# A change to a kernel

A Trainium2 kernel in raw Bass. Each change is traced through the code before it is run; then its result is given, and at the end why.

## The inputs

From the reference program:

~~~python
D_MODEL = 1024
BATCH = 1
SEQ = 1024
DEPTH = 1
CTX_LEN = 256
GRID_W = 64
D_MIX = D_MODEL
GLA_WIDTH = D_MIX // 2
CONV_WIDTH = D_MIX // 4
POOL_WIDTH = D_MIX - GLA_WIDTH - CONV_WIDTH
GLA_HEADS = 4
GLA_DV = GLA_WIDTH // GLA_HEADS
GLA_DK = GLA_DV // 2
GLA_KEY_WIDTH = GLA_HEADS * GLA_DK
GATE_RANK = 16
GATE_TAU = 16.0
CHUNK = 64
CONV_K = 3
CONV_HEADS = 4
POOL_WINDOWS = (2, 4, 8, 16)
POOL_GROUP = POOL_WIDTH // len(POOL_WINDOWS)
D_FF = 4 * D_MODEL
N_MOD = 6
EPS = 1e-6
Q_OFF = 0
K_OFF = Q_OFF + GLA_KEY_WIDTH
V_OFF = K_OFF + GLA_KEY_WIDTH
G_OFF = V_OFF + GLA_WIDTH
R_OFF = G_OFF + 2 * GATE_RANK
CB_OFF = R_OFF + GLA_WIDTH
CC_OFF = CB_OFF + CONV_WIDTH
CH_OFF = CC_OFF + CONV_WIDTH
P_OFF = CH_OFF + CONV_WIDTH
IN_COLS = P_OFF + POOL_WIDTH
kernel_name = 'hybrid_gla_conv_pool_dit_trunk'
_drawn_inputs = setup_inputs
def setup_inputs(seed: int = 0) -> dict:
    key = jax.random.key(seed)
    ks = jax.random.split(key, 20)
    f32 = jnp.float32
    nrm = lambda k, shape, s: jax.random.normal(k, shape, f32) * s
    return {
        'x': nrm(ks[0], (BATCH, SEQ, D_MODEL), 1.0),
        'c': nrm(ks[1], (BATCH, D_MODEL), 1.0),
        'ctx': nrm(ks[2], (BATCH, CTX_LEN, D_MODEL), 1.0),
        'c_ctx': nrm(ks[3], (D_MODEL,), 1.0),
        'w_mod': nrm(ks[4], (DEPTH, D_MODEL, N_MOD * D_MODEL), 0.5 * D_MODEL ** -0.5),
        'b_mod': nrm(ks[5], (DEPTH, N_MOD * D_MODEL), 0.02),
        'norm1_w': 1.0 + nrm(ks[6], (DEPTH, D_MODEL), 0.02),
        'norm2_w': 1.0 + nrm(ks[7], (DEPTH, D_MODEL), 0.02),
        'w_in': nrm(ks[8], (DEPTH, D_MODEL, IN_COLS), D_MODEL ** -0.5),
        'gla_gate_w': nrm(ks[9], (DEPTH, 2, GATE_RANK, GLA_KEY_WIDTH), GATE_RANK ** -0.5),
        'gla_gate_b': jax.random.uniform(ks[10], (DEPTH, 2, GLA_KEY_WIDTH), f32, 1.0, 5.0),
        'gla_norm_w': 1.0 + nrm(ks[11], (DEPTH, GLA_DV), 0.02),
        'conv_w': nrm(ks[12], (DEPTH, CONV_K, CONV_WIDTH), CONV_K ** -0.5),
        'pool_w': nrm(ks[13], (DEPTH, len(POOL_WINDOWS), POOL_GROUP, POOL_GROUP), POOL_GROUP ** -0.5),
        'pool_scale': 1.0 + nrm(ks[14], (DEPTH, POOL_WIDTH), 0.02),
        'w_out': nrm(ks[15], (DEPTH, D_MIX, D_MODEL), D_MIX ** -0.5),
        'w_mlp1': nrm(ks[16], (DEPTH, D_MODEL, D_FF), D_MODEL ** -0.5),
        'w_mlp2': nrm(ks[17], (DEPTH, D_FF, D_MODEL), D_FF ** -0.5),
        'final_norm_w': 1.0 + nrm(ks[18], (D_MODEL,), 0.02),
    }
def setup_inputs(seed=0):
    import zlib
    import numpy as np
    out = dict(_drawn_inputs(seed))
    spreads = {}
    factors = {'norm1_w': 6.302,
     'norm2_w': 41.263,
     'gla_gate_w': 2.749,
     'gla_norm_w': 64.0,
     'pool_scale': 64.0,
     'final_norm_w': 8.427,
     'ctx': 5.58,
     'c_ctx': 8.0,
     'gla_gate_b': 3.481}
    for name, (base, spread) in spreads.items():
        noise = np.random.default_rng([zlib.crc32(name.encode()), seed]).standard_normal(out[name].shape)
        drawn = base * np.exp(spread * noise) if base else spread * noise
        out[name] = __import__('jax').numpy.asarray(drawn.astype(out[name].dtype))
    for name, factor in factors.items():
        out[name] = (out[name] * factor).astype(out[name].dtype)
    return out
~~~

## The kernel

This version passes the check below. Parts that the changes do not touch are left out, as marked.

~~~python
from contextlib import ExitStack
import concourse.bass as bass
from concourse import mybir
F32 = mybir.dt.float32
F32R = mybir.dt.float32r
U8 = mybir.dt.uint8
U32 = mybir.dt.uint32
ALU = mybir.AluOpType
ACT = mybir.ActivationFunctionType
P = 128
D = 1024
KT = D // P
# ... lines 13 to 15 left out
HALF = 512
# ... lines 17 to 29 left out
KIB = 1024
LINE = 256
# ... lines 32 to 46 left out
PARTS = ((ACC_A, 0, 0, True), (ACC_C, 1, 1, True), (ACC_A, 0, 1, False), (ACC_C, 0, 1, False),
# ... lines 48 to 99 left out
MODS_EARLY, MODS_LATE = (0, 2), (1, 3)
IN_GATES = ((0, 1), (2, 3), (4, 5), (6, 7))
MOD_SLOT = {34 + 4 * _i: KT + _i for _i in range(KT)}
NLATE = 2 * KT
for _g, _q in enumerate((36, 68)):
    put(_q // 8, _q % 8, "md", _g)
for _jobs in PLAN.values():
    _jobs.sort(key=lambda job: (job[0] != "O"))
MIX_ORDER = [0, 1, 6, 7, 4, 2, 3, 5]
GROUPS = 4
ROWS = 32 * GROUPS
FILL = (10, 2)
LOW_AT = 3
H_ORDER = (4, 5, 6, 7, 0, 1, 2, 3)
OUT_DVE = (6, 6)
OUT_POOL = tuple(KT - _n for _n in OUT_DVE)
OUT_ORDER = ((0, 1, 2, 6, 3, 7, 4, 5), (0, 1, 2, 3, 6, 4, 7, 5))
BANKED = ("vt", "kt", "kc", "cs", "u", "A", "ns", "pl", "md")
SMALL = [(_name, _j) for _j in range(KT) for _name in ("rows", "turn")]
for _t in range(NPROJ):
    for _s in range(KT):
        SMALL += [job for job in PLAN.get((_t, _s), ()) if job[0] in BANKED]
S_OF = {job: s for s, job in enumerate(SMALL)}
COLS = {}
_at = 0
for _name, _w in (("cc", 2 * KT), ("bmod", 6 * KT), ("n1", KT), ("n2", KT), ("fw", KT), ("gb", 4),
                  ("gnw", 1), ("cw", 6), ("ps", 2), ("eps", 1), ("one", 1),
                  ("ident", P), ("ones", P), ("inv", 2 * SEG), ("maskf", P), ("maskb", P), ("pw", 2 * P)):
    COLS[_name] = (_at, _at + _w)
    _at += _w
NSMALL = _at
NFIRST = COLS["inv"][0]
# ... lines 132 to 138 stand in the diff
            start = cursor[0]
            cursor[0] += (nbytes + 31) // 32 * 32
            assert cursor[0] <= nc.sbuf_usable_end, cursor
            return start
        raw_at, w_hi_at, w_lo_at = area(8 * KIB), area(8 * KIB), area(8 * KIB)
        raw = at("raw", [P, 2, KT, P], F32, raw_at)
        w_hi = at("w_hi", [P, 2, KT, P], F32R, w_hi_at)
        w_lo = at("w_lo", [P, 2, KT, P], F32R, w_lo_at)
        HA = area(64 * KIB)
# ... lines 148 to 159 stand in the diff
        def one_col(name, i, rows=slice(0, P)):
# ... lines 161 to 169 stand in the diff
        wg_parts = at("wg_parts", [P, KT, 4 * RANK], F32R, STATE)
        PM = area(NSEG * PADW)
        pmask = at("pmask", [P, NSEG, PADW], U8, PM)
        wg = at("wg", [P, KT, 32], F32, PM)
        EARLY = area(4 * KIB)
        gw = at("gw", [P, HEADS, P], F32, EARLY)
        gw_parts = at("gw_parts", [P, HEADS, P], F32R, EARLY)
        gmask = at("gmask", [P, NA], U8, EARLY + 2 * KIB)
        a_f = at("a_f", [P, 4, P], F32, EARLY)
        a_b = at("a_b", [P, 4, P], F32, EARLY + 2 * KIB)
        VCT1 = area(2 * KIB)
        vct1 = at("vct1", [P, HEADS * DV], F32, VCT1)
        a_sum = at("a_sum", [P, 4, P], F32, VCT1)
        ZB = area(16 * KIB)
        ZC = area(16 * KIB)
        ZA = area(16 * KIB)
        ZD = area(8 * KIB)
        ZE = area(16 * KIB)
# ... lines 188 to 194 stand in the diff
        squares_c = at("squares_c", [P, KT, NC], F32, ZT + 8 * KIB)
        rs1 = at("rs1", [P, NA], F32, ZF)
# ... lines 197 to 202 stand in the diff
        vtok = at("vtok", [P, TT, HEADS * DV], F32, ZC)
        ku = at("ku", [P, HEADS, N], F32, ZA)
        t1 = at("t1", [P, NA], F32, ZD)
        ktok = at("ktok", [P, 2, TT, P], F32, ZD)
        vtmp = at("vtmp", [P, NA], F32, ZE)
        mbuf = at("mbuf", [P, 2, N], F32, ZE + 8 * KIB)
        vct0 = at("vct0", [P, HEADS * DV], F32, ZE + 5 * KIB)
        ypool = at("ypool", [P, 2, N], F32, ZE)
        yconv = at("yconv", [P, 2, N], F32, ZE + 8 * KIB)
# ... lines 212 to 228 left out
        X = at("X", [P, KT, N], F32, ZB)
        h_hi = [at("h_hi0", [P, KT, HALF], F32R, ZA + 16 * KIB), at("h_hi1", [P, KT, HALF], F32R, HA)]
        h_lo = [at("h_lo0", [P, KT, HALF], F32R, ZB), at("h_lo1", [P, KT, HALF], F32R, HA + 16 * KIB)]
        SUM_AT = {1: HA + 32 * KIB, 2: HA + 48 * KIB, 4: ZA, 6: ZB + 16 * KIB}
# ... lines 233 to 235 left out
        assert nc.sbuf_usable_end - ZG >= 10 * KIB
# ... lines 237 to 240 left out
        hid = [at("hid0", [P, 2, N], F32, ZG), at("hid1", [P, 2, N], F32, w_lo_at)]
        part_sum = at("part_sum", [P, 2, 2, P], F32, ZG + 8 * KIB)
        held = at("held", [P, KP, P], F32, ZG + 8 * KIB)
        sqx = at("sqx", [P, KT, N], F32, HA + 32 * KIB)
        LATE = ZB - 12 * KIB
        assert LATE >= SMALL_AT + NFIRST * 4
        macc_late = at("macc_late", [P, 2, N], F32, LATE + 4 * KIB)
        t_tmp = at("t_tmp", [P, 2, HALF], F32, w_hi_at + 4 * KIB)
# ... lines 249 to 252 left out
        STAGE_AT = {0: w_hi_at, 3: HA, 5: HA + 4 * KIB, 1: HA + 16 * KIB, 2: HA + 20 * KIB, 4: ZA + 40 * KIB, 6: ZA + 44 * KIB}
        stage = [at(f"stage{n}", [P, 2, HALF], F32R, STAGE_AT[n]) for n in range(NPART)]
        T_EVEN = ((ZA, ZA + 4 * KIB), (ZA + 8 * KIB, ZA + 12 * KIB), (HA + 8 * KIB, HA + 12 * KIB),
                  (HA + 24 * KIB, HA + 28 * KIB), (ZB + 16 * KIB, ZB + 20 * KIB), (ZB + 24 * KIB, ZB + 28 * KIB),
                  (w_lo_at, w_lo_at + 4 * KIB))
        T_LAST = {0: HA + 48 * KIB, 3: HA + 52 * KIB, 1: HA + 56 * KIB, 5: HA + 60 * KIB, 2: HA + 32 * KIB,
                  4: HA + 36 * KIB, 6: HA + 40 * KIB}
# ... lines 260 to 262 left out
        XR_AT = {0: ZA + 16 * KIB, 1: ZA + 20 * KIB, 2: ZB, 3: ZB + 4 * KIB, 4: ZA + 24 * KIB, 5: ZA + 28 * KIB,
                 6: ZB + 8 * KIB, 7: ZB + 12 * KIB}
        XR = [at(f"XR{m}", [P, N], F32, XR_AT[m]) for m in range(KT)]
        RAW_AT = (ZA + 56 * KIB, raw_at)
# ... lines 267 to 271 left out
        main = ctx.enter_context(nc.psum_tensor("main", [P, 2, N], F32))
        ob = ctx.enter_context(nc.psum_tensor("ob", [P, N], F32))
        sm = ctx.enter_context(nc.psum_tensor("sm", [P, 2, HALF], F32))
        def sem(name):
            return ctx.enter_context(nc.semaphore(name))
        small_in_done = sem("small_loaded")
# ... lines 278 to 299 left out
        small_free = [sem("small_free0"), sem("small_free1")]
# ... lines 301 to 326 left out
        mods_late = sem("mods_late")
# ... lines 328 to 409 left out
        def small_freed(s):
            return small_free[s % 2], s // 2 + 1
# ... lines 412 to 471 left out
        def _(sp):
            sp.dma_start(small[:, 0:NFIRST], small_in[:, 0:NFIRST]).then_inc(small_in_done, 16)
# ... lines 474 to 481 left out
            def load_mod(n):
                if n >= 2:
                    sp.wait_ge(mod_taken, n - 1)
                sp.dma_start(mbuf[:, n % 2, :], wm2[MODS_EARLY[n // KT], n % KT]).then_inc(mbuf_loaded[n % 2], 16)
# ... lines 486 to 495 left out
            sp.dma_start(small[:, NFIRST:NSMALL], small_in[:, NFIRST:NSMALL]).then_inc(masks_loaded, 16)
# ... lines 497 to 508 left out
            def load_late(i):
                if i >= 4:
                    sp.wait_ge(late_taken, i - 3)
                sp.dma_start(mbuf_late[:, i % 4, :], wm2[MODS_LATE[i % 2], i // 2]).then_inc(late_loaded[i % 4], 16)
# ... lines 513 to 530 left out
            def load_w1(pair, b, stream):
                for row in range(2):
                    sp.dma_start(raw1[b][:, row, :, :].rearrange("p k c -> p (k c)"),
                                 wstream[bass.ds(stream + row, 1)].rearrange("a p c -> p (a c)")).then_inc(w1_loaded[b], 16)
# ... lines 535 to 627 left out
        def _(pool):
# ... lines 629 to 635 left out
            link(pool.tensor_scalar(hi, wg[:, :, :], 1.0, None, ALU.mult))
            pool.tensor_tensor(lo, wg[:, :, :], hi.bitcast(F32), ALU.subtract).then_inc(wg_split, 1)
            def split(b, n, linked):
                pool.tensor_tensor(w_hi[:, b, :, :], raw[:, b, :, :], ones.unsqueeze(1).broadcast_to([P, KT, P]),
                                   ALU.mult).then_inc(linked, 1)
# ... lines 641 to 643 left out
            def backward_states(h):
# ... lines 645 to 648 left out
                for q in range(NCH - 1):
# ... lines 650 to 652 left out
                    pool.tensor_tensor(scaled_state[DK:P, :], tst[DK:P, h % 2, c, :], decay[DK:P, h, c:c + 1].broadcast_to([DK, DV]),
                                       ALU.mult).then_inc(states_scaled, 1)
# ... lines 655 to 657 left out
            for t in range(NPROJ):
# ... lines 659 to 667 left out
                if t >= 2 and PROJ[t - 2] in ("P0", "P1"):
# ... lines 669 to 672 left out
                    a = COLS["inv"][0] + i * SEG
                    link(pool.tensor_tensor(y, y, small[:, a:a + SEG].unsqueeze(1).broadcast_to([P, NSEG, SEG]), ALU.mult))
# ... lines 675 to 746 left out
            for n, half in enumerate((1, 0)):
                cols = slice(half * HALF, (half + 1) * HALF)
                pool.wait_ge(rs3_copied, n + 1)
                for k in range(OUT_DVE[n], KT):
                    pool.tensor_tensor(XR[k][:, cols], XR[k][:, cols], rs2[:, cols], ALU.mult).then_inc(out_scaled, 1)
        @block.tensor
        def _(pe):
            def of_a(k):
                return a_hi[:, k, :], a_lo[:, k, :]
            def product(bank, slot, parts, order=range(KT), ready=None, after=None):
                for n, k in enumerate(order):
# ... lines 758 to 761 left out
                    for w, x, begin, end in ((w_hi, h, first, False), (w_hi, l, False, False), (w_lo, h, False, last)):
                        for half in range(2):
                            ins = pe.matmul(main[:, bank, half * HALF:(half + 1) * HALF], w[:, slot, k, :],
# ... lines 765 to 768 left out
            def half_product(bank, slot, parts, half, order=range(KT), ready=None, within=None, beside=None):
                for n, k in enumerate(order):
# ... lines 771 to 777 left out
                    for w, x, begin, end in ((w_hi, h, n == 0, False), (w_hi, l, False, False),
                                             (w_lo, h, False, n == KT - 1)):
                        ins = pe.matmul(main[:, bank, half * HALF:(half + 1) * HALF], w[:, slot, k, :],
                                        x[:, half * HALF:(half + 1) * HALF], start=begin, stop=end)
                return ins
            def squares_summed(acc_made, nth, s_out, half):
                pe.wait_ge(acc_made, KT + half)
                cols = slice(half * HALF, (half + 1) * HALF)
                pe.matmul(sm[:, half, :], ones, acc2[:, cols], start=True, stop=False)
                pe.wait_ge(sq_last, 2 * nth + half + 1)
                pe.matmul(sm[:, half, :], ones, sq2[:, cols], start=False, stop=True).then_inc(s_out, 1)
            def context_product(t, m):
                dst = ob[:, (m % 2) * HALF:(m % 2) * HALF + NC]
# ... lines 791 to 799 left out
            def modulation_rows(j):
# ... lines 801 to 804 left out
                for k in range(KT):
                    g = k % GROUPS
                    ins = pe.matmul(sm[32 * g:32 * g + 32, s % 2, 0:2 * P], silu_wide[:, k, :], wmod[j][:, k, :],
                                    start=(k < GROUPS), stop=(k >= KT - GROUPS))
                ins.then_inc(small_done, 1)
            def modulation_turned(j):
                s = S_OF[("turn", j)]
                if s >= 2:
                    pe.wait_ge(*small_freed(s - 2))
                pe.wait_ge(*small_freed(S_OF[("rows", j)]))
                for q in range(2):
                    ins = pe.matmul(sm[:, s % 2, 2 * q:2 * q + 2], mrow[:, j % 2, q * P:(q + 1) * P], fold[0:ROWS, :],
                                    start=True, stop=True)
                ins.then_inc(small_done, 1)
            def keep_busy(count):
                for _ in range(count):
                    pe.matmul(main[:, 0, 0:NFIRST], ones, small[:, 0:NFIRST], start=True, stop=True)
            pe.wait_ge(small_in_done, 16)
            keep_busy(FILL[0])
            pe.wait_ge(c_ready, 1)
            def sums_of(squares, halves, first, last):
                for half in halves:
                    ins = pe.matmul(main[:, 1, half * HALF:(half + 1) * HALF], ones, squares[:, half * HALF:(half + 1) * HALF],
                                    start=first, stop=last)
                return ins
            pe.wait_ge(squares_c_added, 2)
            for q in range(2):
                ins = pe.matmul(ob[:, HALF:HALF + NC], ones, squares_c[:, q, :], start=q == 0, stop=q == 1)
# ... lines 833 to 842 left out
            keep_busy(FILL[1])
# ... lines 844 to 848 left out
            def v_to_tokens(h, i):
# ... lines 850 to 853 left out
                for q in range(4 if i < 2 else 2):
                    ins = pe.transpose(sm[:, b, q * P:(q + 1) * P], vtmp[:, (4 * i + q) * P:(4 * i + q + 1) * P], ident)
                ins.then_inc(small_done, 1)
            def k_to_tokens(h, i):
                b = begin_small(("kt", h, i))
                pe.wait_ge(*main_freed(M_OF[f"K{h // 2}"]))
                for q in range(4):
                    ins = pe.transpose(sm[:, b, q * P:(q + 1) * P], ku[:, h, (4 * i + q) * P:(4 * i + q + 1) * P], ident)
                ins.then_inc(small_done, 1)
            def kc_to_tokens(p):
                b = begin_small(("kc", p))
                pe.wait_ge(*ctx_freed(M_OF[f"K{p}"]))
                for hh in range(2):
                    for q in range(2):
                        ins = pe.transpose(sm[:, b, (2 * hh + q) * P:(2 * hh + q + 1) * P],
                                           kuc[:, 2 * p + hh, q * P:(q + 1) * P], ident)
                ins.then_inc(small_done, 1)
            def context_state(p):
# ... lines 872 to 874 left out
                for hh in range(2):
                    h = 2 * p + hh
                    for q, v in enumerate((vct0, vct1)):
                        ins = pe.matmul(sm[:, b, hh * DV:(hh + 1) * DV], kctok[:, h, q, :], v[:, h * DV:(h + 1) * DV],
                                        start=(q == 0), stop=(q == 1))
                ins.then_inc(small_done, 1)
            def updates(h, n):
# ... lines 882 to 887 left out
                for q in range(4):
                    for r, b in enumerate(banks):
                        rows, c = slice(r * CH, (r + 1) * CH), chunks_of(n + r)[q]
                        ins = pe.matmul(sm[:, b, q * DV:(q + 1) * DV], ktok[rows, h % 2, c // 2, :],
# ... lines 892 to 894 left out
            def scores(h, i, d):
# ... lines 896 to 899 left out
                for q in range(4):
                    for r in range(2):
                        t = slice((8 * i + 2 * q + r) * CH, (8 * i + 2 * q + r + 1) * CH)
                        keys = slice(r * CH, (r + 1) * CH)
                        for e, b in enumerate(banks):
                            rows = slice(e * DK, (e + 1) * DK)
                            ins = pe.matmul(sm[keys, b, q * P + r * CH:q * P + (r + 1) * CH], ku[rows, h, t], qe[rows, h, t],
# ... lines 907 to 909 left out
            def outputs(h, i):
# ... lines 911 to 918 left out
                for q in range(4):
                    t = 4 * i + q
                    for c in range(2):
                        dv = slice(c * CH, (c + 1) * CH)
                        for r in range(2):
                            keys = slice(r * CH, (r + 1) * CH)
                            pe.matmul(ob[dv, chunk_place(2 * t + r)], vtok[keys, t, h * DV + c * CH:h * DV + (c + 1) * CH],
                                      a_sum[keys, q, keys], start=(i == 0 and q == 0), stop=False, skip_group_check=True)
                for n in range(8 * i, 8 * i + 8):
                    for c in range(2):
                        dv = slice(c * CH, (c + 1) * CH)
                        ins = pe.matmul(ob[dv, chunk_place(n)], tst[:, h % 2, n, dv], qe[:, h, n * CH:(n + 1) * CH],
                                        start=False, stop=(i == 1 and n >= NCH - 2), skip_group_check=True)
                ins.then_inc(o_done, 1)
            def head_sums(h, i):
                b = begin_small(("ns", h, i))
                pe.wait_ge(sqo_made, h + 1)
                pe.matmul(sm[:, b, :], ones, sqo[:, i * HALF:(i + 1) * HALF], start=True, stop=True).then_inc(small_done, 1)
            def pool_product(i, half):
# ... lines 938 to 940 left out
                a = COLS["pw"][0] + i * P
                pe.matmul(sm[:, b, :], small[:, a:a + P], ypool[:, i, half * HALF:(half + 1) * HALF],
                          start=True, stop=True).then_inc(small_done, 1)
            def mod_product(g):
                b = begin_small(("md", g))
                pe.wait_ge(mod_taken, KT * (g + 1))
                for j in range(KT):
                    ins = pe.matmul(sm[:, b, j:j + 1], macc[:, j * P:(j + 1) * P], ones[:, 0:1], start=True, stop=True)
# ... lines 949 to 951 left out
            def gate_products(j):
# ... lines 953 to 960 left out
                pe.matmul(ob[:, (m % 2) * HALF:(m % 2) * HALF + NC], gw_parts[:, j, :], zsb[:, N:NA], start=True, stop=True)
                for half in range(2):
                    ins = pe.matmul(main[:, m % 2, half * HALF:(half + 1) * HALF], gw_parts[:, j, :],
                                    zsb[:, half * HALF:(half + 1) * HALF], start=True, stop=True)
                ins.then_inc(tile_done, 1)
            def first_product_of(k, m, rows, parts, first=True, last=True):
                for n, (w, x, c) in enumerate(parts):
                    begin, end = first and k == 0 and n == 0, last and k == KT - 1 and n == len(parts) - 1
                    for half in range(2):
                        pe.matmul(main[rows, m, half * HALF:(half + 1) * HALF], w,
                                  x[:, k, half * HALF:(half + 1) * HALF], start=begin, stop=end)
                    ins = pe.matmul(ob[rows, m * HALF:m * HALF + NC], w, c[:, k, :], start=begin, stop=end)
# ... lines 973 to 977 left out
            def gate_low(k):
                narrow, hi = slice(0, 2 * RANK), wg_parts[:, k, 0:2 * RANK]
                pe.wait_ge(h1_lo, 2 * k + 1)
                for half in range(2):
                    pe.matmul(main[narrow, 0, half * HALF:(half + 1) * HALF], hi,
# ... lines 983 to 985 left out
                ins = pe.matmul(ob[narrow, 0:NC], hi, c_lo[:, k, :], start=False, stop=k == KT - 1, skip_group_check=k == KT - 1)
# ... lines 987 to 1096 left out
            def plain_tile(b):
                if b == 0:
                    pe.wait_ge(mods_late, 2)
# ... lines 1100 to 1188 left out
            def last_sums(n, half):
# ... lines 1190 to 1196 left out
                pe.matmul(bank(2 + n), ones, sqx[:, KT - 1, cols], start=False, stop=True).then_inc(sums3_done, 1)
# ... lines 1198 to 1204 left out
        def _(act):
# ... lines 1206 to 1217 left out
            act.activation(csig[:, :], col("cc"), ACT.Exp, scale=-1.0).then_inc(c_exp, 1)
            act.wait_ge(ctx_loaded, 16)
            def copy_rows(j):
# ... lines 1221 to 1224 left out
                act.activation(mrow[:, j % 2, :], sm[0:ROWS, s % 2, 0:2 * P], ACT.Copy).then_inc(small_free[s % 2], 1)
# ... lines 1226 to 1251 left out
            for k in range(KT):
# ... lines 1253 to 1260 left out
                else:
                    act.wait_ge(x_scaled, k + 3)
                    act.activation(a_hi[:, k, :], xs[:, k, 0:N], ACT.Identity, bias=ab1[:, k, 0:1]).then_inc(h1_hi, 1)
                act.wait_ge(c1_scaled, k // 4 + 1)
                act.activation(c_hi[:, k, :], xs[:, k, N:NA], ACT.Identity, bias=ab1[:, k, 1:2],
                               scale=ab1[:, k, 3:4]).then_inc(c1_hi, 1)
                act.activation(xs[:, k, N:NA], xs[:, k, N:NA], ACT.Identity, bias=ab1[:, k, 1:2],
                               scale=ab1[:, k, 3:4]).then_inc(c1_hi, 1)
# ... lines 1269 to 1277 left out
            def v_to_tokens(h, i):
                s = S_OF[("vt", h, i)]
                act.wait_ge(small_done, s + 1)
                if i < 2:
                    act.activation(vtok[:, 4 * i:4 * i + 4, h * DV:(h + 1) * DV],
                                   sm[:, s % 2, :].rearrange("p (t e) -> p t e", t=4), ACT.Copy).then_inc(small_free[s % 2], 1)
                else:
                    act.activation(vct0[:, h * DV:(h + 1) * DV], sm[:, s % 2, 0:DV], ACT.Copy)
                    act.activation(vct1[:, h * DV:(h + 1) * DV], sm[:, s % 2, DV:2 * DV], ACT.Copy).then_inc(small_free[s % 2], 1)
            def k_to_tokens(h, i):
                s = S_OF[("kt", h, i)]
                act.wait_ge(small_done, s + 1)
                act.activation(ktok[:, h % 2, 4 * i:4 * i + 4, :], sm[:, s % 2, :].rearrange("p (t e) -> p t e", t=4),
                               ACT.Copy).then_inc(small_free[s % 2], 1)
            def kc_to_tokens(p):
                s = S_OF[("kc", p)]
                act.wait_ge(small_done, s + 1)
                act.activation(kctok[:, 2 * p:2 * p + 2, :, :], sm[:, s % 2, :].rearrange("p (h q e) -> p h q e", h=2, q=2),
                               ACT.Copy).then_inc(small_free[s % 2], 1)
            def context_state(p):
                s = S_OF[("cs", p)]
                act.wait_ge(small_done, s + 1)
                act.activation(state[:, 2 * p:2 * p + 2, :], sm[:, s % 2, 0:2 * DV].rearrange("p (h e) -> p h e", h=2),
                               ACT.Copy).then_inc(small_free[s % 2], 1)
            def updates(h, n):
# ... lines 1303 to 1315 left out
                act.activation(tst[DK:P, h % 2, c[a] - 1:c[b - 1]:2, :], src[DK:P, a:b], ACT.Copy).then_inc(small_free[s % 2], 1)
# ... lines 1317 to 1322 left out
            def outputs(h, i):
                if i == 1:
# ... lines 1325 to 1328 left out
                    act.activation(sqo[:, :], ob[:, :], ACT.Square).then_inc(sqo_made, 1)
# ... lines 1330 to 1334 left out
            def pool_product(i, half):
                s = S_OF[("pl", i, half)]
                act.wait_ge(small_done, s + 1)
                act.activation(ypool[:, i, half * HALF:(half + 1) * HALF], sm[:, s % 2, :], ACT.Copy,
                               scale=one_col("ps", i)).then_inc(small_free[s % 2], 1)
# ... lines 1340 to 1342 left out
            def after_g():
# ... lines 1344 to 1346 left out
                act.activation(zsb[0:32, N:NA], ob[0:32, 0:NC], ACT.Copy).then_inc(z_copied, 1)
                act.wait_ge(z_copied, 1)
                act.activation(zsb[64:96, :], zsb[0:32, :].bitcast(F32), ACT.Copy).then_inc(z_copied, 1)
            def v_context_out(h, m):
# ... lines 1351 to 1353 left out
                act.activation(vtmp[:, N:NA], ob[:, (m % 2) * HALF:(m % 2) * HALF + NC], ACT.Copy).then_inc(ctx_free[m % 2], 1)
            def after_v(h, m):
# ... lines 1356 to 1359 left out
                act.activation(vtmp[:, 0:N], main[:, m % 2, :], ACT.Copy).then_inc(main_free[m % 2], 1)
            def gates(j):
                m = M_OF[f"g{j}"]
                act.wait_ge(gate_min, j + 1)
                act.activation(t2[:, 0:N], main[:, m % 2, :], ACT.Abs, bias=one_col("gb", j)).then_inc(main_free[m % 2], 1)
                act.activation(t2[:, N:NA], ob[:, (m % 2) * HALF:(m % 2) * HALF + NC], ACT.Abs,
                               bias=one_col("gb", j)).then_inc(ctx_free[m % 2], 1)
# ... lines 1367 to 1481 left out
            def high(half, k):
                act.wait_ge(h2_scaled, half * KT + H_ORDER.index(k) + 1)
                act.activation(h_hi[half][:, k, :], xg[:, half, k, :], ACT.Identity, bias=mods[:, 1, k:k + 1]).then_inc(hid_hi, 1)
            def first_highs():
                act.wait_ge(mods_late, 1)
# ... lines 1487 to 1548 left out
            def relu_squared(odd, row, half, count, src=None):
                y = hid_block(odd, row, half)
# ... lines 1551 to 1573 left out
            def copy_out(i, odd, n, acc, at, row, half):
                act.wait_ge(hid_prod, i * NPART + (at + 1 - 2 * NPART))
                act.activation(hid_block(odd, row, half), hid_bank(acc, odd), ACT.Copy).then_inc(y_copied, 1)
# ... lines 1577 to 1686 left out
            def scale_out(n, half):
                cols = slice(half * HALF, (half + 1) * HALF)
                for k in range(OUT_DVE[n], KT):
                    act.wait_ge(out_scaled, sum(OUT_POOL[:n]) + k - OUT_DVE[n] + 1)
                    act.activation(XR[k][:, cols], XR[k][:, cols], ACT.Copy, scale=one_col("fw", k)).then_inc(out_made_act, 1)
# ... lines 1692 to 1702 left out
                    square_out(NPROD + read, m, slice(half * HALF, (half + 1) * HALF))
            scale_out(0, 1)
            last_rsqrt(1, 0)
            scale_out(1, 0)
        @block.vector
        def _(dve):
# ... lines 1709 to 1715 stand in the diff
            tt(silu_c[:, :], csig[:, :], col("cc"), ALU.mult)
            dve.wait_ge(wide_cleared, 1)
            tt(silu_wide[:, :, 0:2], csig[:, :].rearrange("p (k v) -> p k v", v=2),
               col("cc").rearrange("p (k v) -> p k v", v=2), ALU.mult)
            link(tt(fold[:, :], ident[:, 0:2], ident[:, 32:34], ALU.add))
            link(tt(fold[:, :], fold[:, :], ident[:, 64:66], ALU.add))
            tt(fold[:, :], fold[:, :], ident[:, 96:98], ALU.add).then_inc(c_ready, 1)
# ... lines 1723 to 1729 stand in the diff
            for q in (4, 2):
                tt(squares_c[:, 0:q, :], squares_c[:, 0:q, :], squares_c[:, q:2 * q, :], ALU.add).then_inc(squares_c_added, 1)
                if q == 4:
                    dve.wait_ge(squares_c_added, 1)
            def scale_context(q):
                part = xs[:, 4 * q:4 * q + 4, N:NA]
                tt(part, part, rs1[:, N:NA].unsqueeze(1).broadcast_to([P, 4, NC]), ALU.mult).then_inc(c1_scaled, 1)
# ... lines 1737 to 1747 left out
            def low1(k):
# ... lines 1749 to 1753 left out
                else:
                    stt(out=a_lo[:, k, :], in0=xs[:, k, 0:N], scalar=ab1[:, k, 0:1], in1=a_hi[:, k, :].bitcast(F32),
# ... lines 1756 to 1758 left out
            def scale1(k):
                stt(out=xs[:, k, 0:N], in0=xs[:, k, 0:N], scalar=ab1[:, k, 2:3], in1=rs1[:, 0:N], op0=ALU.mult,
                    op1=ALU.mult).then_inc(x_scaled, 1)
# ... lines 1762 to 1765 left out
            def copy_rows(j):
                s = S_OF[("rows", j)]
                dve.wait_ge(small_done, s + 1)
                dve.tensor_copy(mrow[:, j % 2, :], sm[0:ROWS, s % 2, 0:2 * P]).then_inc(small_free[s % 2], 1)
            for half in (1, 0):
                cols = slice(half * HALF, (half + 1) * HALF)
                dve.wait_ge(rs1_made, 6 - 2 * half)
                tt(xs[:, 0, cols], xs[:, 0, cols], rs1[:, cols], ALU.mult).then_inc(x_scaled, 1)
# ... lines 1774 to 1777 left out
            ts(square_place(0), xs[:, 0, 0:N], ab1[:, 0, 2:3], ab1[:, 0, 0:1], ALU.mult, ALU.add).then_inc(x_scaled, 1)
# ... lines 1779 to 1794 left out
            dve.tensor_copy(zsb[96:128, 0:N], main[32:64, 0, :])
            dve.tensor_copy(zsb[96:128, N:NA], ob[32:64, 0:NC])
            dve.wait_ge(z_copied, 1)
            tt(zsb[32:64, 0:N], main[0:32, 0, :], zsb[0:32, 0:N].bitcast(F32), ALU.subtract).then_inc(main_free[0], 1)
            tt(zsb[32:64, N:NA], ob[0:32, 0:NC], zsb[0:32, N:NA].bitcast(F32), ALU.subtract).then_inc(ctx_free[0], 1)
            weight_low(1)
            def chain_states(h, part):
# ... lines 1802 to 1805 left out
                for q in range(steps * part, steps * (part + 1)):
                    if q >= 1:
                        dve.wait_ge(states_forward, (NCH - 1) * h + q)
                    stt(out=tst[0:DK, h % 2, q + 1, :], in0=tst[0:DK, h % 2, q, :], scalar=decay[0:DK, h, q:q + 1],
                        in1=tst[0:DK, h % 2, q + 1, :], op0=ALU.mult, op1=ALU.add).then_inc(states_forward, 1)
            def scores(h, i, d):
# ... lines 1812 to 1815 left out
                dve.copy_predicated(dst[:, :, :], col(mask).bitcast(U32).unsqueeze(1).broadcast_to([P, 4, P]),
                                    sm[:, s % 2, :].rearrange("p (t q) -> p t q", t=4)).then_inc(small_free[s % 2], 1)
# ... lines 1818 to 1822 left out
                    dve.wait_ge(a_ready, 2 * h + i + 1)
            def head_sums(h, i):
                if i == 1:
                    dve.wait_ge(rso_made, 2 * (h + 1))
                    tt(y_gla(h).rearrange("p t (r e) -> p t r e", r=2), from_chunks(ob[:, :]), from_chunks(rso[:, :]),
                       ALU.mult).then_inc(y_normed, 1)
                    dve.wait_ge(y_normed, h + 1)
# ... lines 1830 to 1837 stand in the diff
            jobs = {"ch": chain_states, "A": scores, "ns": head_sums, "md": mod_product}
            def gates(j):
                m = M_OF[f"g{j}"]
                dve.wait_ge(tile_done, m + 1)
                ts(t1[:, 0:N], main[:, m % 2, :], one_col("gb", j), 0.0, ALU.add, ALU.min)
                ts(t1[:, N:NA], ob[:, (m % 2) * HALF:(m % 2) * HALF + NC], one_col("gb", j), 0.0, ALU.add,
                   ALU.min).then_inc(gate_min, 1)
# ... lines 1845 to 1850 left out
                link(dve.tensor_tensor_scan(out=t2[:, :], data0=gmask[:, :], data1=t1[:, :], initial=0.0,
                                            op0=ALU.mult, op1=ALU.add))
# ... lines 1853 to 1856 left out
                ts(kuc[f, j, :], t2[f, N:NA], -1.0, t2[f, NA - 1:NA], ALU.mult, ALU.add)
# ... lines 1858 to 1860 left out
            def add_modulation(n):
                g, k = n // KT, n % KT
                dve.wait_ge(mbuf_loaded[n % 2], 16 * (n // 2 + 1))
                if k == 0:
                    if g >= 1:
                        dve.wait_ge(small_done, S_OF[("md", g - 1)] + 1)
                    ins = ts(macc[:, :], mbuf[:, n % 2, :], silu_c[:, 2 * k:2 * k + 1], None, ALU.mult)
                else:
                    dve.wait_ge(mod_taken, n)
                    ins = stt(out=macc[:, :], in0=mbuf[:, n % 2, :], scalar=silu_c[:, 2 * k:2 * k + 1],
                              in1=macc[:, :], op0=ALU.mult, op1=ALU.add)
# ... lines 1872 to 1875 left out
            def after_k(p, m):
                dve.wait_ge(gate_exp, 2 * p + 2)
                for h, rows, place in halves(p):
                    ins = tt(ku[place, h, :], main[rows, m % 2, :], ku[place, h, :], ALU.mult)
                ins.then_inc(main_free[m % 2], 1)
                for h, rows, place in halves(p):
                    ins = tt(kuc[place, h, :], ob[rows, (m % 2) * HALF:(m % 2) * HALF + NC], kuc[place, h, :], ALU.mult)
                ins.then_inc(ctx_free[m % 2], 1)
            def after_q(p, m):
                for h, rows, place in halves(p):
                    ins = stt(out=qe[place, h, :], in0=main[rows, m % 2, :], scalar=float(DK) ** -0.5,
                              in1=qe[place, h, :], op0=ALU.mult, op1=ALU.mult)
                ins.then_inc(main_free[m % 2], 1)
            def after_p(i, m):
# ... lines 1890 to 1893 left out
                link(dve.tensor_tensor_scan(out=cpad[:, :, :].rearrange("p s t -> p (s t)"),
                                            data0=pmask[:, :, :].rearrange("p s t -> p (s t)"),
                                            data1=upad[:, :, :].rearrange("p s t -> p (s t)"), initial=0.0,
                                            op0=ALU.mult, op1=ALU.add))
# ... lines 1898 to 1903 left out
            def after_ch(i, m):
                dve.wait_ge(*main_freed(M_OF[f"CC{i}"]))
                z = zpad[:, :, 1:1 + SEG]
                tt(z, z, main[:, m % 2, :].rearrange("p (s t) -> p s t", t=SEG), ALU.mult).then_inc(main_free[m % 2], 1)
                dve.wait_ge(*main_freed(m))
                y = yconv[:, i, :].rearrange("p (s t) -> p s t", t=SEG)
                link(ts(y, zpad[:, :, 0:SEG], one_col("cw", 3 * i), None, ALU.mult))
                for j in (1, 2):
                    link(stt(out=y, in0=zpad[:, :, j:j + SEG], scalar=one_col("cw", 3 * i + j), in1=y,
                             op0=ALU.mult, op1=ALU.add))
            def after_cb(i, m):
                tt(yconv[:, i, :], main[:, m % 2, :], yconv[:, i, :], ALU.mult).then_inc(main_free[m % 2], 1)
            def log_sigmoid(h):
# ... lines 1917 to 1919 left out
                stt(out=rsig[:, :], in0=main[:, m % 2, :], scalar=0.0, in1=rsig[:, :], op0=ALU.min,
                    op1=ALU.subtract).then_inc(r_min, 1)
            def gated(h):
                m = M_OF[f"R{h}"]
                dve.wait_ge(r_sig, h + 1)
                tt(rsig[:, :], main[:, m % 2, :], rsig[:, :], ALU.mult).then_inc(main_free[m % 2], 1)
                dve.wait_ge(*main_freed(m))
                stt(out=y_gla(h), in0=y_gla(h), scalar=col("gnw"), in1=by_tile(rsig[:, :]), op0=ALU.mult,
                    op1=ALU.mult).then_inc(y_gated, 1)
# ... lines 1929 to 1958 left out
            def add_late(i):
# ... lines 1960 to 1964 left out
                stt(out=macc_late[:, i % 2, :], in0=mbuf_late[:, i % 4, :], scalar=silu_c[:, 2 * (i // 2):2 * (i // 2) + 1],
                    in1=macc_late[:, i % 2, :], op0=ALU.mult, op1=ALU.add).then_inc(late_taken, 1)
# ... lines 1967 to 1970 left out
            def residual(m0, g, acc_made, sq_made, nth, before, between):
                dve.memset(acc2[:, :], 0.0).then_inc(acc_made, 1)
                dve.wait_ge(acc_made, 1)
                def add(i, b):
                    dve.wait_ge(tile_done, i * 2 + (m0 + b + 1))
                    xk = X[:, bass.ds(i * 2 + b, 1), :]
                    stt(out=xk, in0=main[:, 1 - b:2 - b, :], scalar=mods[:, g, bass.ds(i * 2 + b, 1)], in1=xk,
                        op0=ALU.mult, op1=ALU.add).then_inc(main_free[1 - b], 1)
# ... lines 1979 to 1989 left out
                def add_half(k, half, s_out):
                    cols = slice(half * HALF, (half + 1) * HALF)
                    stt(out=X[:, k, cols], in0=main[:, (k + 1) % 2, cols], scalar=mods[:, g, k:k + 1], in1=X[:, k, cols],
                        op0=ALU.mult, op1=ALU.add).then_inc(s_out, 1)
# ... lines 1994 to 2010 left out
            def scale(half, k):
                cols = slice(half * HALF, (half + 1) * HALF)
                dve.wait_ge(xg_made, xg_count(k, half))
                tt(xg[:, half, k, :], xg[:, half, k, :], rs2[:, cols], ALU.mult).then_inc(h2_scaled, 1)
            def low(half, n):
                k = H_ORDER[n]
                if half == 0 and n == 0:
                    dve.wait_ge(x_stored[0], 16)
                dve.wait_ge(hid_hi, half * KT + n + 1)
                stt(out=h_lo[half][:, k, :], in0=xg[:, half, k, :], scalar=mods[:, 1, k:k + 1],
# ... lines 2021 to 2028 stand in the diff
                dve.wait_ge(rs2_made, 1)
                scale(0, H_ORDER[0])
                scale(0, H_ORDER[1])
                low(0, 0)
            def next_blocks():
                late_modulation(1)
# ... lines 2035 to 2074 left out
            def t_made(pair, odd, n, kind=""):
                b11, b12, b21, b22 = (hid_block(odd, row, half) for row in range(2) for half in range(2))
# ... lines 2077 to 2108 left out
            def add_out(i, odd, n, acc, at, row, half):
                dve.wait_ge(hid_prod, i * NPART + (at + 1 - 2 * NPART))
                dve.wait_ge(y_copied, i * 3 + (-3 if n == 1 else -5 if n == 0 else -4))
                y = hid_block(odd, row, half)
                tt(y, y, hid_bank(acc, odd), ALU.add).then_inc(y_added, 1)
            def third_out(i, odd):
# ... lines 2115 to 2117 left out
                stt(out=y, in0=y, scalar=0.0, in1=y, op0=ALU.max, op1=ALU.mult).then_inc(y_squared, 1)
            tt(shift_dif[:, :], mods[:, 1, KP:KT], mods[:, 1, 0:KP], ALU.subtract).then_inc(dif_made, 1)
            tt(h_raw[1][:, :, :], xg[:, 1, 0:KP, :], xg[:, 0, 0:KP, :], ALU.subtract).then_inc(sum_made, 1)
            dve.wait_ge(sum_made, 1)
            sum_raw(2, 1, mods[:, 1, KP:KT], h_raw[1])
# ... lines 2123 to 2127 left out
            sum_raw(6, 0, mods[:, 1, KP:KT], h_raw[2])
# ... lines 2129 to 2208 left out
            def read(c, s, j, pairs=(0, 1)):
                acc, row, half, _ = PARTS[j]
                cols = slice(half * HALF, (half + 1) * HALF)
                at = c * (2 * NPROD) + s * NPROD
                for q in pairs:
                    m = 4 * s + 2 * q + row
# ... lines 2215 to 2217 left out
                    stt(out=XR[m][:, cols], in0=product_bank(s, acc, q), scalar=mods[:, 3, m:m + 1], in1=XR[m][:, cols],
                        op0=ALU.mult, op1=ALU.add).then_inc(x_added, 1)
# ... lines 2220 to 2274 left out
            def scale_out(n, half, blocks):
                cols = slice(half * HALF, (half + 1) * HALF)
                dve.wait_ge(rs3_made, n + 1)
                for k in blocks:
                    stt(out=XR[k][:, cols], in0=bank(4 + n), scalar=one_col("fw", k), in1=XR[k][:, cols], op0=ALU.mult,
                        op1=ALU.mult).then_inc(out_made, 1)
# ... lines 2281 to 2294 left out
def kernel(**inputs):
# ... lines 2296 to 2304 left out
    at = {}
# ... lines 2306 to 2309 left out
        at[name] = start
# ... lines 2311 to 2342 left out
    small = np.zeros((P, NSMALL), np.float32)
# ... lines 2344 to 2360 left out
~~~

## The check

Each version is built for the chip and then run in the instruction-level simulator with its race detector on. The run must end, and the outputs must be finite and agree with the reference within bounds. A version can fail by a data race, a semaphore race, a deadlock, NaN or inf, wrong values, a read of memory that it has not written, or a refusal by the build. The simulator fills memory that was never written with NaN and refuses most reads of bytes that still belong to an earlier tile.

## Change 1, to the kernel above

~~~diff
--- before.py
+++ after.py
@@ -132,7 +132,7 @@
 def hybrid_trunk(nc, wstream, wg_in, wm1, wm2, xt, ct, small_in, gw_in, out):
     ctx = ExitStack()
     with ctx:
-        cursor = [(nc.sbuf_base + 63) // 64 * 64]
+        cursor = [(nc.sbuf_base + LINE - 1) // LINE * LINE]
         def at(name, shape, dt, offset):
             return nc.alloc_sbuf_tensor_at(name, shape, dt, offset=offset)
         def area(nbytes):
@@ -148,12 +148,14 @@
         a_hi = at("a_hi", [P, KT, N], F32R, HA)
         a_lo = at("a_lo", [P, KT, N], F32R, HA + 32 * KIB)
         wmod = [at(f"wmod{j}", [P, KT, 2 * P], F32, HA + (j % 2 * 32 + j // 2 * 8) * KIB) for j in range(KT)]
-        mods = at("mods", [P, 4, KT], F32, area(KT * 16))
         GAIN2 = area(KT * 4)
         gain2 = at("gain2", [P, KT], F32, GAIN2)
         shift_dif = at("shift_dif", [P, KP], F32, GAIN2)
         SMALL_AT = area(NSMALL * 4)
         small = at("small", [P, NSMALL], F32, SMALL_AT)
+        BMOD = COLS["bmod"][0]
+        mods = small[:, BMOD + 2 * KT:BMOD + 6 * KT].rearrange("p (m k) -> p m k", m=4)
+        scale_bias = small[:, BMOD + KT:BMOD + 2 * KT]
         def col(name, rows=P):
             a, b = COLS[name]
             return small[0:rows, a:b]
@@ -161,9 +163,6 @@
             return small[rows, COLS[name][0] + i:COLS[name][0] + i + 1]
         ident, ones = col("ident"), col("ones")
         silu_c = at("silu_c", [P, 2 * KT], F32, area(64))
-        AB1 = area(KT * 16)
-        ab1 = at("ab1", [P, KT, 4], F32, AB1)
-        csig = at("csig", [P, 2 * KT], F32, AB1)
         decay = at("decay", [P, HEADS, NCH], F32, area(4 * NCH * 4))
         STATE = area(4 * P * 4)
         state = at("state", [P, HEADS, DV], F32, STATE)
@@ -188,7 +187,7 @@
         ZT = area(16 * KIB)
         ZF = cursor[0]
         assert nc.sbuf_usable_end - ZF >= 18 * KIB, nc.sbuf_usable_end - ZF
-        assert len({place % LINE for place in (raw_at, w_hi_at, w_lo_at, HA, STATE, EARLY, ZB)}) == 1
+        assert {place % LINE for place in (raw_at, w_hi_at, w_lo_at, HA, STATE, EARLY, ZB)} == {0}
         xs = at("xs", [P, KT, NA], F32, ZB)
         squares1 = at("squares1", [P, 6, N], F32, ZA + 8 * KIB)
         squares1_late = at("squares1_late", [P, 2, N], F32, ZT)
@@ -197,6 +196,8 @@
         mrow = at("mrow", [ROWS, 2, 2 * P], F32, ZF + 5 * KIB)
         silu_wide = at("silu_wide", [P, KT, 32], F32, ZE + 9 * KIB)
         fold = at("fold", [P, 2], F32, ZE + 10 * KIB)
+        ab1 = at("ab1", [P, KT, 4], F32, ZE + 7 * KIB)
+        csig = at("csig", [P, 2 * KT], F32, ZE + 10 * KIB + 64)
         c_hi = at("c_hi", [P, KT, NC], F32R, ZT)
         c_lo = at("c_lo", [P, KT, NC], F32R, ZT + 8 * KIB)
         qe = at("qe", [P, HEADS, N], F32, ZB)
@@ -1709,7 +1710,7 @@
             link = chain(dve, dve_chain)
             tt, ts, stt = dve.tensor_tensor, dve.tensor_scalar, dve.scalar_tensor_tensor
             dve.wait_ge(small_in_done, 16)
-            ts(mods[:, 0, :], small[:, COLS["bmod"][0] + KT:COLS["bmod"][0] + 2 * KT], 1.0, None, ALU.add)
+            ts(scale_bias[:, :], scale_bias[:, :], 1.0, None, ALU.add)
             dve.wait_ge(c_exp, 1)
             link(ts(csig[:, :], csig[:, :], 1.0, None, ALU.add))
             link(dve.reciprocal(csig[:, :], csig[:, :]))
@@ -1723,7 +1724,7 @@
             def modulation(k):
                 s = S_OF[("turn", k)]
                 dve.wait_ge(small_done, s + 1)
-                ts(ab1[:, k, 2:4], sm[:, s % 2, 2:4], mods[:, 0, k:k + 1], one_col("n1", k), ALU.add, ALU.mult)
+                ts(ab1[:, k, 2:4], sm[:, s % 2, 2:4], scale_bias[:, k:k + 1], one_col("n1", k), ALU.add, ALU.mult)
                 ts(ab1[:, k, 0:2], sm[:, s % 2, 0:2], one_col("bmod", k), None, ALU.add).then_inc(small_free[s % 2], 1)
                 dve.wait_ge(*ab_ready(k))
             dve.wait_ge(squares_c_made, 1)
@@ -1830,8 +1831,8 @@
             def mod_product(g):
                 s = S_OF[("md", g)]
                 dve.wait_ge(small_done, s + 1)
-                a = COLS["bmod"][0] + (2 + MODS_EARLY[g]) * KT
-                tt(mods[:, MODS_EARLY[g], :], sm[:, s % 2, 0:KT], small[:, a:a + KT], ALU.add).then_inc(small_free[s % 2], 1)
+                row = mods[:, MODS_EARLY[g], :]
+                tt(row, sm[:, s % 2, 0:KT], row, ALU.add).then_inc(small_free[s % 2], 1)
                 dve.wait_ge(*small_freed(s))
                 if MODS_EARLY[g] == 2:
                     link(stt(out=gain2[:, :], in0=mods[:, 2, :], scalar=1.0, in1=col("n2"), op0=ALU.add, op1=ALU.mult))
@@ -2021,8 +2022,8 @@
                     in1=h_hi[half][:, k, :].bitcast(F32), op0=ALU.add, op1=ALU.subtract).then_inc(lo_made, 1)
             def late_modulation(g):
                 dve.wait_ge(late_turned, g + 1)
-                a = COLS["bmod"][0] + (2 + MODS_LATE[g]) * KT
-                tt(mods[:, MODS_LATE[g], :], ob[:, g * HALF:g * HALF + KT], small[:, a:a + KT], ALU.add).then_inc(mods_late, 1)
+                row = mods[:, MODS_LATE[g], :]
+                tt(row, ob[:, g * HALF:g * HALF + KT], row, ALU.add).then_inc(mods_late, 1)
                 dve.wait_ge(mods_late, g + 1)
             def first_blocks():
                 late_modulation(0)
~~~

### Trace

1. The diff, hunk by hunk.
- `cursor` now starts on a 256-byte multiple instead of a 64-byte one.
- The 128-byte `mods` area goes. `mods` becomes a view of `small`, columns `BMOD + 2*KT` to `BMOD + 6*KT`; `scale_bias` is a view of columns `BMOD + KT` to `BMOD + 2*KT`.
- The 128-byte `AB1` area, shared by `ab1` and `csig`, goes.
- The alignment assert asks for residue 0 at seven places.
- `ab1` goes to `ZE + 7 KiB`, `csig` to `ZE + 10 KiB + 64`.
- The first VectorE write becomes `ts(scale_bias[:, :], scale_bias[:, :], 1.0, None, ALU.add)`, in place.
- `modulation(k)` reads `scale_bias[:, k:k + 1]` in place of `mods[:, 0, k:k + 1]`.
- `mod_product` and `late_modulation` add PSUM to a `mods` row in place. Semaphores and counts are unchanged.

2. Alignment. `raw`, `w_hi`, `w_lo` and `HA` take whole KiB, so all four starts are 0 mod 256. The column widths up to `inv` are 16+48+8+8+8+4+1+6+2+1+1+128+128 = 359. Then come `2*SEG` and 512. With `SEG = GRID_W = 64` (its definition is not printed, so this is a reading) `NSMALL` is 999, 3996 bytes, padded to 4000. Between `HA`'s end and `STATE` lie gain2 32, small 4000, silu_c 64, decay 4*16*4 = 256 with 16 chunks, in total 4352 = 17*256. The removed areas were 128+128 = 256 bytes, so relative residues do not move, and the old assert already made the seven places equal. With `raw_at` now 0, the set is `{0}`. The area total shrinks by 256 bytes while the base rounding can grow by at most 192, so the space asserts against `nc.sbuf_usable_end` are no tighter.

3. Operand shapes. `BMOD` is 16. `scale_bias` is columns 24:32 and `mods` is 32:64, rearranged to [P, 4, 8]. Row g is columns 32+8g to 40+8g, which is exactly the bias row that the old `(2 + MODS_EARLY[g]) * KT` offset named. The value bias+product therefore lands where the bias was, and each row is added to once: rows 0 and 2 early, rows 1 and 3 late. The instructions take one PSUM tensor and one SBUF tensor, fp32, which VectorE may read. Exact overlap of input and output is element for element.

4. Do the views survive as long as the old `mods`? `LATE >= SMALL_AT + NFIRST * 4` keeps late buffers beyond column 359, and both views end at column 64. The second DMA writes only `small[:, NFIRST:NSMALL]`. No printed later writer touches columns 24:64 besides the new VectorE ones.

5. Who reads columns 24:64 of `small`, under any name, while VectorE now writes them? The old code wrote the +1 result to `mods`, so `small` was read-only after its load. PE runs:
`pe.wait_ge(small_in_done, 16)`, `keep_busy(FILL[0])`, with `FILL[0]` = 10. The body is `pe.matmul(main[:, 0, 0:NFIRST], ones, small[:, 0:NFIRST], start=True, stop=True)`. Its moving operand is columns 0:359 on all 128 partitions, and that contains 24:32.

6. Is that read ordered with the new write? VectorE runs `dve.wait_ge(small_in_done, 16)` and then directly the in-place `ts` on columns 24:32. Both engines are released by the same increment of 16 from SP's first load. PE's ten matmuls issue before its next wait, `pe.wait_ge(c_ready, 1)`. VectorE's write comes before its next wait, `dve.wait_ge(c_exp, 1)`, and `c_exp` is incremented by ScalarE's `csig` activation, which does not wait for PE on the printed lines. No semaphore from PE reaches VectorE before the write, and `keep_busy` increments nothing at all. The Trainium skill's overview states that the engines run in parallel and are joined only by semaphores.

7. Trips. In the first matmul the read of columns 24:32 may meet the bias, the bias plus one, or the write in progress. For the fifth and the tenth the same holds, since only `c_ready` separates PE from VectorE and it comes after them. The write comes before `c_ready` on VectorE, so it cannot be later than the fill by construction. The pair PE-read and VectorE-write on 32 bytes per partition is unordered. The fill's product is thrown away, because later groups start `main` afresh, so the numbers do not suffer; the detector judges accesses, not use.

8. The second fill, `keep_busy(FILL[1])`, has 2 matmuls. Its read of columns 24:32 comes after PE passed `c_ready`, incremented by VectorE after the write. Of columns 32:64, the next written are 32:40, in `mod_product(0)`, behind `small_done` from PE's later `md` products. PE program order and completion order place that fill before them, since the matmuls complete in program order. This one closes.

9. `csig` at `ZE+10 KiB+64` to `+128`: `silu_wide` spans 9 to 10 KiB and `fold` takes the first 8 bytes at 10 KiB, so they are disjoint. `mbuf` slot 0 covers `ZE+8` to `+12 KiB`; its loads must already wait for `fold` and `silu_wide`, whose readers are later than `csig`'s last read before `c_ready`. The lines with that wait are left out.

10. `ab1` at `ZE+7 KiB`, 128 bytes. `vtmp` takes 5 KiB and `vct0` 5 to 7 KiB, so both end before it. `squares1` starts at `ZA+8 KiB` and holds 6*4 KiB, so it ends at `ZA+32 KiB` = `ZE+8 KiB`. Its sixth block covers `ZE+4` to `+8 KiB`, so `ab1` lies over that block's columns 768 to 799. Does `modulation(0)` write `ab1` before block 5 has been summed, or does a square land on it afterwards? The writer and the order of the sums stand in left-out lines, so this stays open as a second possible race or corruption. `ypool` covers the same bytes only after projections that follow `ab1`'s use.

11. Weighing. The unordered pair of step 6 stands on printed lines alone, at the very start of the kernel, and no schedule orders it. The `ab1` overlap is possible but undecided and comes later. The layout asserts hold, so the build is expected to go through. The forecast is a data race on `small` columns 24:32 between the fill matmuls and VectorE's in-place bias increment.

Verdict before the run: it fails with a data race (chance of passing: 4 in 100).

### Result

The version failed with a data race.

~~~text
RaceCondition: Single-core race (core 0)
READ(small_64) without proper synchronization with prior op WRITE(small_64) which is DVE instruction #1, but this READ is only synchronized with DVE instructions through #0.
Prior Instruction I-7556 : DVE TensorScalarPtr wait:S[small_loaded]>=16 out=[dt.float32@small_64_set+24:[[999, 128], [1, 8]]] in=[dt.float32@small_64_set+24:[[999, 128], [1, 8]], 1] op0=AluOpType.add reverse0=False op1=AluOpType.bypass reverse1=False apply_transpose=False is_tensor_scalar_addr=False is_scalar_tensor_tensor=False is_tensor_tensor_scan=False negate_second_output=False 
Current Instruction I-1646 :  PE Matmult wait:S[small_loaded]>=16 out=[dt.float32@main_set:[[2048, 128], [1, 359]]] in=[dt.float32@small_64_set:[[999, 128], [1, 359]], dt.float32@small_64_set+231:[[999, 128], [1, 128]]] start_tensor_calc=True stop_tensor_calc=True tile_size=(128, 128) tile_position=(0, 0) 
~~~

## Trying a fix

Steps 5 and 6 found this fault. I-7556 is the in-place `ts` on `scale_bias`, offset 24 and 8 wide; I-1646 is the first fill matmul, whose moving operand is 359 columns from offset 0. Offset 231 is `ones`. The fill should skip the columns VectorE rewrites.

~~~diff
--- before.py
+++ after.py
@@ -820,5 +820,5 @@
             def keep_busy(count):
                 for _ in range(count):
-                    pe.matmul(main[:, 0, 0:NFIRST], ones, small[:, 0:NFIRST], start=True, stop=True)
+                    pe.matmul(main[:, 0, COLS["n1"][0]:NFIRST], ones, small[:, COLS["n1"][0]:NFIRST], start=True, stop=True)
             pe.wait_ge(small_in_done, 16)
             keep_busy(FILL[0])
~~~

`n1` starts at column 64, just past `mods`, so both fills read only columns 64 to 359, loaded by the first DMA and rewritten by no printed line. The 295 output columns stay within one bank and are discarded. No count or space total moves. The remaining risk is the new place of `ab1`, over the sixth block of `squares1`, whose ordering stands in left-out lines. Chance of passing: 80 in 100.

The patched version passed the check.

The run confirms that the moving operand was the unordered read; the patched version was not run on a chip. The patch cures the fault, since both fills leave columns 24:64 alone. It gives up 64 streamed columns in each fill matmul and nothing of the change. A PE increment after the first fill, awaited before VectorE's in-place `ts`, would be another place to mend, at the price of an overlap.

## Why change 1 failed

Two engines released by one semaphore increment are not ordered with each other by it. A write on one and a read of the same bytes on the other need an order between them, through a semaphore or a chain of semaphores. The rule comes from the message, and the Trainium skill's overview agrees. Before the change, the sum went to a separate `mods` tensor, which the fill did not read. On a chip the mixed read would only alter a product that is discarded. VectorE's own value does not depend on PE, and the printed first groups of `main` begin with a start flag.

The trace in hindsight. Steps 5 to 7 decided it. One sentence of step 7 is false: that the write "cannot be later than the fill by construction". `c_ready` places the write before what PE does after its wait, not before the fill, so the write may come before, during or after any of the ten matmuls. The next sentence of step 7, that the pair is unordered, is the right one. Step 4 also has a slip that changes nothing: only `mods` ends at column 64, and `scale_bias` ends at column 32. Step 9 rested on left-out lines for the `mbuf` loads ("must already wait"), as did step 10 for the order of `ab1` and `squares1`. Step 10's possible second fault is also in the patched version, which keeps `ab1` at `ZE + 7 * KIB`. That pass settles the doubt for the check, and settles nothing about a chip. Steps 2, 3 and 8 raised no fault, and the patched version keeps that layout and those in-place rows.

To carry over. When a result buffer is folded into a table that was read-only after its load, list every reader of the rewritten columns, including wide slices that merely cover them and warm-up matmuls whose product is discarded, and find what orders each with the new write.
